# A change to a kernel

A Trainium2 kernel in Tile for eight cores. Each change is traced through the code before it is run; then its result is given, and at the end why.

## The inputs

From the reference program:

~~~python
D_MODEL = 1024
BATCH = 1
SEQ = 1024
DEPTH = 2
N_MIXERS = 4
BLOCK = 128
CONV_K = 4
ROPE_THETA = 10000.0
EPS = 1e-6
LN_EPS = 1e-5
DEEPNORM_ALPHA = (2 * DEPTH) ** 0.25
DEEPNORM_BETA = (8 * DEPTH) ** -0.25
GDN_HEADS = 8
GDN_DK = 128
GDN_DV = 128
GDN_CHUNK = 64
GDN_QK = GDN_HEADS * GDN_DK
GDN_V = GDN_HEADS * GDN_DV
GDN_CONV = 2 * GDN_QK + GDN_V
GDN_IN = GDN_CONV + GDN_V + 2 * GDN_HEADS
SWA_HEADS = 16
SWA_KV_HEADS = 2
SWA_HD = 64
SWA_WINDOW = 128
SWA_Q = SWA_HEADS * SWA_HD
SWA_KV = SWA_KV_HEADS * SWA_HD
SWA_IN = SWA_Q + 2 * SWA_KV + SWA_Q
FOX_HEADS = 16
FOX_HD = 64
FOX_W = FOX_HEADS * FOX_HD
FOX_IN = 4 * FOX_W + FOX_HEADS
MLSTM_HEADS = 8
MLSTM_DQK = 64
MLSTM_DV = 128
MLSTM_CHUNK = 64
MLSTM_QKW = MLSTM_HEADS * MLSTM_DQK
MLSTM_V = MLSTM_HEADS * MLSTM_DV
MLSTM_IN = 2 * MLSTM_QKW + 3 * MLSTM_V + 2 * MLSTM_HEADS
kernel_name = "hybrid_interleaved_gdn_swa_fox_mlstm"
~~~

The reference program's inputs, by name, type and shape, before any split over the cores:

~~~text
x: bfloat16 [1, 1024, 1024]
a_w_in: bfloat16 [1, 1024, 4112]
a_conv: bfloat16 [1, 4, 3072]
a_a_log: bfloat16 [1, 8]
a_dt_bias: bfloat16 [1, 8]
a_norm_g: bfloat16 [1, 128]
a_w_out: bfloat16 [1, 1024, 1024]
b_w_in: bfloat16 [1, 1024, 2304]
b_sinks: bfloat16 [1, 16]
b_w_out: bfloat16 [1, 1024, 1024]
c_w_in: bfloat16 [0, 1024, 4112]
c_f_bias: bfloat16 [0, 16]
c_q_norm: bfloat16 [0, 64]
c_k_norm: bfloat16 [0, 64]
c_w_out: bfloat16 [0, 1024, 1024]
d_w_in: bfloat16 [0, 1024, 4112]
d_conv: bfloat16 [0, 4, 1024]
d_gate_bias: bfloat16 [0, 16]
d_norm_g: bfloat16 [0, 128]
d_w_out: bfloat16 [0, 1024, 1024]
ln_g: bfloat16 [2, 1024]
ln_b: bfloat16 [2, 1024]
~~~

## The kernel

This version passes the check below.

~~~python
import numpy as np
import ml_dtypes
import concourse.bass as bass
from concourse import mybir
from concourse.libnrt import ArmIdentity
from concourse.kernels.custom_comms.operand import get_peer_info
BF = mybir.dt.bfloat16
F32 = mybir.dt.float32
ACT = mybir.ActivationFunctionType
ALU = mybir.AluOpType
AX = mybir.AxisListType
GROUPS = [list(range(8))]
PHYS = {ArmIdentity(k, n=128).logical: ArmIdentity(k, n=128).pa for k in range(128)}
ALPHA = float(4.0 ** 0.25)
EPS, LN_EPS = 1e-6, 1e-5
NEG = -1.0e30
def input_shard_spec():
    return {}
def _constants():
    p = np.arange(128)
    eye = np.eye(128)
    upper = (p[:, None] <= p[None, :]).astype(np.float64)
    strict_u = (p[:, None] < p[None, :]).astype(np.float64)
    lvl = []
    for l in range(7):
        s = 1 << l
        colblk = np.arange(64) // s
        lvl.append(((p[:, None] // (2 * s) == colblk[None, :]) & (p[:, None] % (2 * s) >= s)).astype(np.float64))
    rot = np.zeros((128, 128))
    for h in (0, 64):
        for d in range(32):
            rot[h + d + 32, h + d] = -1.0
            rot[h + d, h + d + 32] = 1.0
    ones = np.ones((128, 128))
    mats = [eye, upper, ones, strict_u, rot] + lvl
    cst = np.concatenate(mats, axis=1).astype(ml_dtypes.bfloat16)
    inv = 10000.0 ** (-np.arange(32, dtype=np.float32) / np.float32(32.0))
    pos = np.arange(1024, dtype=np.float32)
    ang = (pos[None, :] * np.tile(inv, 4).astype(np.float32)[:, None]).astype(np.float32)
    cs = np.stack([np.cos(ang), np.sin(ang)]).reshape(2, 128, 8, 128).transpose(2, 1, 0, 3)
    i = p[:, None]
    prev = np.where(p[None, :] > i, 0.0, NEG)
    cur = np.where(p[None, :] <= i, 0.0, NEG)
    mk = []
    for r in range(8):
        row = np.concatenate([np.full((128, 128), NEG) if r == 0 else prev, cur], axis=1)
        mk.append(np.concatenate([row, row], axis=1))
    cs = np.ascontiguousarray(cs.reshape(8, 128, 256)).astype(ml_dtypes.bfloat16)
    mk = np.stack(mk).astype(ml_dtypes.bfloat16)
    return cst, cs, mk
class Op:
    __slots__ = ("calls", "opts", "reads", "writes", "deps", "succ", "prio", "idx", "start", "end", "tiles", "lat", "key", "eng", "kind", "boost")
class Rec:
    POOL_OF = {"ps": 8}
    def __init__(self, nc, limits):
        self.nc, self.limits = nc, limits
        self.eng = dict(V=nc.vector, S=nc.scalar, P=nc.gpsimd, T=nc.tensor)
        self.ops = []
        self.t0 = 0.0
        self.arrive = []
        self.boost = 0.0
        self.noMerge = False
    @staticmethod
    def region(ap):
        t = ap.tensor
        size = 1
        for d in t.shape[1:]:
            size *= int(d)
        gran = 1 if size <= 64 else 16
        try:
            off = int(ap.offset)
            pats = [(int(a), int(b)) for a, b in list(ap.ap)[1:]]
        except Exception:
            return t, frozenset(range(0, (size + gran - 1) // gran))
        base = off % size
        idx = np.array([base])
        for st_, n_ in pats:
            if st_ == 0:
                continue
            idx = (idx[:, None] + np.arange(n_)[None, :] * st_).reshape(-1)
        return t, frozenset(np.unique(idx // gran).tolist())
    @staticmethod
    def is_ap(x):
        return hasattr(x, "tensor") and hasattr(x, "ap") and not hasattr(x, "mls")
    @staticmethod
    def psum(ap):
        return "PSUM" in str(ap.tensor.space) or ap.tensor.tag.startswith("ps_")
    @staticmethod
    def nfree(ap):
        n_ = 1
        for d in ap.shape[1:]:
            n_ *= int(d)
        return n_
    def cost(self, e, m, out, ins, kw):
        n_ = max([self.nfree(a) for a in ins + [out]])
        ps_ = any(self.psum(a) for a in ins + [out])
        slow = ps_ or any("float32" in str(a.dtype) for a in ins if self.nfree(a) > 1)
        if e == "T":
            return 0.006 + max(self.nfree(out), 56) * 0.00049
        if e == "V":
            if m in ("tensor_copy",):
                if ps_:
                    return 0.065 + n_ * (0.00052 if "bfloat16" in str(ins[0].dtype) else 0.00104)
                return 0.065 + n_ * 0.0003
            if m in ("tensor_reduce", "bn_stats", "reciprocal", "scalar_tensor_tensor") or slow:
                return 0.07 + n_ * 0.00104
            return 0.07 + n_ * 0.00052
        if e == "S":
            return 0.1 + n_ * 0.00078
        if m == "tensor_tensor" and kw.get("op", None) == ALU.pow:
            return 0.4 + 0.15 * n_
        if m == "tensor_copy" or m == "memset":
            return 0.06 + n_ * 0.0007
        if m == "tensor_tensor":
            return 0.08 + n_ * 0.002
        return 0.1 + n_ * 0.0038
    def add(self, opts, merge=False):
        calls = []
        reads, writes = {}, {}
        for e, m, args, kw in opts:
            names = list(args)
            out = kw.get("out", names[0] if names else None)
            ins = [a for a in list(args)[(0 if "out" in kw else 1):] if self.is_ap(a)]
            ins += [v for k_, v in kw.items() if k_ not in ("out", "accum_out") and self.is_ap(v)]
            outs_ = [out] + ([kw["accum_out"]] if kw.get("accum_out") is not None else [])
            if e == "T" and kw.get("start") is False:
                reads_extra = [out]
            else:
                reads_extra = []
            k2 = dict(kw)
            if m == "tensor_tensor" and len(args) > 3:
                k2["op"] = args[3]
            c = self.cost(e, m, out, ins, k2)
            calls.append((e, c, [(m, args, kw)]))
            if not reads and not writes:
                for a in ins + reads_extra:
                    t, r = self.region(a)
                    o_ = reads.setdefault(t.name, [t, set()])
                    o_[1].update(r)
                for a in outs_:
                    t, r = self.region(a)
                    o_ = writes.setdefault(t.name, [t, set()])
                    o_[1].update(r)
        kind = None
        for e, m, args, kw in opts:
            if e == "S" and m == "activation":
                kind = str(args[2] if len(args) > 2 else kw.get("func")).split(".")[-1]
        if merge and self.ops and not self.noMerge:
            last = self.ops[-1]
            if last.opts[0][0] == "T" and set(last.writes) == set(writes):
                e, c, cl = calls[0]
                le, lc, lcl = last.opts[0]
                last.opts[0] = (e, lc + c, lcl + cl)
                for nm, (t, r) in reads.items():
                    if nm in last.writes:
                        continue
                    last.reads.setdefault(nm, [t, set()])[1].update(r)
                for nm, (t, r) in writes.items():
                    last.writes[nm][1].update(r)
                return last
        return self.push(calls, reads, writes, kind)
    def push(self, calls, reads, writes, kind=None, lat=0.0):
        o = Op()
        o.opts, o.reads, o.writes, o.kind, o.lat = calls, reads, writes, kind, lat
        o.boost = self.boost
        o.idx = len(self.ops)
        self.ops.append(o)
        return o
    def custom(self, e, cost, fn, reads, writes, lat=0.0):
        rd, wr = {}, {}
        for src, dst in ((reads, rd), (writes, wr)):
            for a in src:
                t, r = self.region(a)
                dst.setdefault(t.name, [t, set()])[1].update(r)
        return self.push([(e, cost, [(None, fn, None)])], rd, wr, None, lat)
    def load(self, ap, t):
        o = self.custom("D", 0.0, None, [], [ap])
        o.start = t
        return o
    def run(self, start=0.0, verbose=False):
        ops = self.ops
        lastw, rds = {}, {}
        lns = [o for o in ops if o.kind == "Ln"]
        for o in ops:
            o.deps, o.succ = {}, []
            def dep(p, lat):
                if p is not o:
                    o.deps[p] = max(o.deps.get(p, 0.0), lat)
            for nm, (t, r) in o.reads.items():
                lw = lastw.get(nm, {})
                for b in r:
                    if b in lw:
                        dep(lw[b], 1.0)
            for nm, (t, r) in o.writes.items():
                lw = lastw.setdefault(nm, {})
                rr = rds.setdefault(nm, {})
                for b in r:
                    if b in lw:
                        dep(lw[b], 0.5)
                    for q in rr.get(b, ()):
                        dep(q, 0.5)
            for nm, (t, r) in o.reads.items():
                rr = rds.setdefault(nm, {})
                for b in r:
                    rr.setdefault(b, []).append(o)
            for nm, (t, r) in o.writes.items():
                for b in r:
                    lastw[nm][b] = o
                    rds[nm][b] = []
            if o.kind == "Tanh":
                for q in lns:
                    dep(q, 0.0)
        for o in ops:
            for p in o.deps:
                p.succ.append(o)
        def lat(p, o):
            if p.opts[0][0] == "T" and o.opts[0][0] == "T":
                return 0.0
            base = 0.16 if p.opts[0][0] != "T" else 0.22
            return base * (1.0 if o.deps[p] >= 0.5 else 0.0) + p.lat
        for o in reversed(ops):
            c = min(x[1] for x in o.opts)
            o.prio = c + max([s.prio + lat(o, s) for s in o.succ], default=0.0)
        users = {}
        for o in ops:
            o.tiles = []
            for d in (o.reads, o.writes):
                for nm, (t, r) in d.items():
                    tg = t.tag.rsplit("_", 2)[0] if t.tag not in self.limits else t.tag
                    for key in self.limits:
                        if t.source_name == key or tg == key or t.tag.startswith(key + "_"):
                            if nm not in [x[0] for x in o.tiles]:
                                o.tiles.append((nm, key))
                            users.setdefault(nm, set()).add(o.idx)
                            break
        left = {nm: len(u) for nm, u in users.items()}
        free = dict(self.limits)
        held = {}
        engs = {e: start for e in ("V", "S", "P", "T")}
        npred = {o: len(o.deps) for o in ops}
        ready = {}
        releases = []
        done_order = []
        pending = set(ops)
        def finish(o):
            pending.discard(o)
            done_order.append(o)
            for s in o.succ:
                npred[s] -= 1
                if npred[s] == 0:
                    ready[s] = max([q.end + lat(q, s) for q in s.deps] + [0.0])
            for nm, key in o.tiles:
                left[nm] -= 1
                held[nm] = max(held.get(nm, 0.0), o.end)
                if left[nm] == 0:
                    releases.append((held[nm] + 0.16, key))
        for o in ops:
            if npred[o] == 0:
                ready[o] = 0.0
        for o in list(ops):
            if o.opts[0][0] == "D":
                o.end = o.start
                ready.pop(o, None)
                finish(o)
        t = start
        got = set()
        while ready:
            best = None
            releases.sort()
            while releases and releases[0][0] <= t:
                free[releases.pop(0)[1]] += 1
            nxt = None
            for e in ("T", "V", "S", "P"):
                if engs[e] > t:
                    nxt = engs[e] if nxt is None else min(nxt, engs[e])
                    continue
                cand = None
                for o, rt in ready.items():
                    opt = next((x for x in o.opts if x[0] == e), None)
                    if opt is None:
                        continue
                    if rt > t:
                        nxt = rt if nxt is None else min(nxt, rt)
                        continue
                    need = {}
                    for nm, key in o.tiles:
                        if nm not in got:
                            need[key] = need.get(key, 0) + 1
                    if any(free[k_] < v for k_, v in need.items()):
                        continue
                    if any(max(engs[x[0]], t) + x[1] < t + opt[1] - 1e-9 for x in o.opts if x[0] != e):
                        continue
                    p_ = o.prio + o.boost
                    if cand is None or p_ > cand[0]:
                        cand = (p_, o, opt)
                if cand is not None:
                    best = (e, cand[1], cand[2])
                    break
            if best is None:
                if releases:
                    nxt = releases[0][0] if nxt is None else min(nxt, releases[0][0])
                if nxt is None or nxt <= t:
                    msg = [(sorted(o.writes)[:1], [k for _, k in o.tiles]) for o in ready]
                    raise RuntimeError(f"schedule stuck at {t} {free} {msg}")
                t = nxt
                continue
            e, o, opt = best
            ready.pop(o)
            for nm, key in o.tiles:
                if nm not in got:
                    got.add(nm)
                    free[key] -= 1
            o.eng, o.start, o.end = opt, t, t + opt[1]
            engs[e] = o.end
            finish(o)
        todo = sorted([o for o in ops if o.opts[0][0] != "D"], key=lambda o: (o.start, o.idx))
        end = max(o.end for o in todo)
        if verbose:
            print("SCHED end", round(end, 2), {e: round(sum(o.eng[1] for o in todo if o.eng[0] == e), 1) for e in "TVSP"})
        for o in todo:
            e, c, calls = o.eng
            for m, args, kw in calls:
                if m is None:
                    args()
                else:
                    getattr(self.eng[e], m)(*args, **kw)
        self.ops = []
        return end
class Eng:
    def __init__(self, rec, *names):
        self.rec, self.names = rec, names
    def __getattr__(self, m):
        def f(*args, **kw):
            e = self.names[0]
            return self.rec.add([(e, m, args, kw)], merge=(e == "T"))
        return f
class Any:
    def __init__(self, rec):
        self.rec = rec
    def copy(self, out, in_):
        return self.rec.add([("V", "tensor_copy", (out, in_), {}), ("S", "copy", (out, in_), {})])
    def scale(self, out, in_, s):
        return self.rec.add([("V", "tensor_scalar", (out, in_, s, None, ALU.mult), {}), ("S", "mul", (out, in_, s), {})])
    def affine(self, out, in_, scale, bias):
        return self.rec.add([
            ("V", "tensor_scalar", (out, in_, scale, bias, ALU.mult, ALU.add), {}),
            ("S", "activation", (out, in_, ACT.Identity), dict(bias=bias, scale=scale))])
    def tt(self, out, a, b, op):
        return self.rec.add([("V", "tensor_tensor", (out, a, b, op), {}), ("P", "tensor_tensor", (out, a, b, op), {})])
def kernel(tc, ins, outs):
    nc = tc.nc
    out = outs[0]
    cst_np, cs_np, mk_np = _constants()
    cst_d = nc.inline_tensor(cst_np, name="kcst")
    cs_d = nc.inline_tensor(cs_np, name="kcs")
    mk_d = nc.inline_tensor(mk_np, name="kmk")
    pid = nc.sync.partition_id()
    ppid = nc.gpsimd.partition_id()
    rec = Rec(nc, {"ps": 8, "tmpb": 8, "tmpf": 4})
    V, S, P, T, X = Eng(rec, "V"), Eng(rec, "S"), Eng(rec, "P"), Eng(rec, "T"), Any(rec)
    ENGS = {mybir.EngineType.PE, mybir.EngineType.Activation, mybir.EngineType.DVE, mybir.EngineType.Pool}
    pipe = [1.05]
    def ld(q, dst, s_, f=1.0):
        q.dma_start(dst, s_)
        pipe[0] += max(0.06, Rec.nfree(dst) * 256 / 330e3 * f)
        rec.load(dst, pipe[0] + 1.6)
    def issue(start=0.0):
        with tc.manual_schedule(engines=ENGS):
            return rec.run(start, verbose=True)
    with tc.sbuf_pool(name="sb", bufs=1) as sb, tc.psum_pool(name="ps", bufs=8) as pp:
        pool_a = tc.tile_pool(name="pa", bufs=1, side="right")
        pa = pool_a.__enter__()
        cur = [sb]
        def ps(shape=(128, 512), dt=F32):
            return pp.tile(list(shape), dt, tag="ps", name="pst")
        def tl(shape, dt, name):
            return cur[0].tile(list(shape), dt, name=name)
        def ta(shape, dt, name):
            return pa.tile(list(shape), dt, name=name)
        nc.scalar.preload_act_table_set("natural_log_exp_and_others")
        cst = tl((128, 1088), BF, "cst")
        x_all = ta((128, 8, 1024), BF, "x_all")
        wq = ta((128, 3, 8, 128), BF, "wqkv")
        wl = ta((128, 8, 16), BF, "wl")
        wz = ta((128, 8, 128), BF, "wz")
        w_in = ins["a_w_in"][0].rearrange("(k p) c -> p k c", p=128)
        xv = ins["x"][0].rearrange("(i p) c -> p i c", p=128)
        for i, n_ in ((0, 1), (1, 1), (2, 2)):
            ld(nc.sync, x_all[:, i:i + n_, :], xv[:, i:i + n_, :])
        ld(nc.scalar, cst[:, 0:384], cst_d[:, 0:384])
        convw = tl((12, 128), BF, "convw")
        hrow = tl((128, 2), BF, "hrow")
        ld(nc.sync, wl[:], w_in[:, :, 4096:4112], 4.5)
        ld(nc.sync, hrow[:, 0:1], ins["a_a_log"][0:1, bass.ds(pid, 1)].to_broadcast((128, 1)))
        ld(nc.sync, hrow[:, 1:2], ins["a_dt_bias"][0:1, bass.ds(pid, 1)].to_broadcast((128, 1)))
        ld(nc.sync, convw[:], ins["a_conv"][0].rearrange("j (s c) -> (j s) c", s=3)[:, bass.ds(pid * 128, 128)])
        ld(nc.sync, wq[:, 1], w_in[:, :, bass.ds(pid * 128 + 1024, 128)], 1.85)
        ld(nc.sync, x_all[:, 4:8, :], xv[:, 4:8, :])
        ld(nc.sync, cst[:, 384:1088], cst_d[:, 384:1088])
        for s in (0, 2):
            ld(nc.sync, wq[:, s], w_in[:, :, bass.ds(pid * 128 + s * 1024, 128)], 1.85)
        ld(nc.sync, wz[:], w_in[:, :, bass.ds(pid * 128 + 3072, 128)], 1.85)
        ng = tl((128, 128), BF, "ng")
        ld(nc.sync, ng[:], ins["a_norm_g"][0:1, :].to_broadcast((128, 128)))
        gb8 = tl((16, 128), BF, "gb8")
        ld(nc.sync, gb8[0:8, :], ins["ln_g"][0].rearrange("(k p) -> k p", p=128))
        ld(nc.sync, gb8[8:16, :], ins["ln_b"][0].rearrange("(k p) -> k p", p=128))
        wo0 = tl((128, 8, 1024), BF, "wo0")
        ld(nc.sync, wo0[:], ins["a_w_out"][0].rearrange("(k p) c -> p k c", p=128))
        x_own = tl((128, 1024), BF, "x_own")
        ld(nc.sync, x_own[:], ins["x"][0][bass.ds(pid * 128, 128), :])
        grow = [tl((128, 1024), BF, f"grow{l}") for l in range(2)]
        brow = [tl((128, 1024), BF, f"brow{l}") for l in range(2)]
        wb = tl((128, 8, 2304), BF, "wb")
        wbv = ins["b_w_in"][0].rearrange("(k p) c -> p k c", p=128)
        ld(nc.sync, wb[:, :, 1024:1280], wbv[:, :, 1024:1280])
        ld(nc.sync, wb[:, :, 0:1024], wbv[:, :, 0:1024])
        cs = tl((128, 2, 128), BF, "cs")
        ld(nc.sync, cs[:], cs_d[bass.ds(pid, 1)].rearrange("o p (t f) -> (o p) t f", t=2))
        maskb = tl((128, 512), BF, "maskb")
        ld(nc.sync, maskb[:], mk_d[bass.ds(pid, 1)].rearrange("o p f -> (o p) f"))
        sink = tl((128, 16), BF, "sink")
        ld(nc.sync, sink[:], ins["b_sinks"][0:1, :].to_broadcast((128, 16)))
        for l in range(2):
            ld(nc.sync, grow[l][:], ins["ln_g"][l:l + 1, :].to_broadcast((128, 1024)))
            ld(nc.sync, brow[l][:], ins["ln_b"][l:l + 1, :].to_broadcast((128, 1024)))
        ld(nc.sync, wb[:, :, 1280:2304], wbv[:, :, 1280:2304])
        eye, upper, ones, su, rot = [cst[:, i * 128:(i + 1) * 128] for i in range(5)]
        def lmask(l):
            return cst[:, 640 + l * 64:704 + l * 64]
        def b4(m, n=4):
            return m.unsqueeze(1).to_broadcast((128, n, 128))
        def col(v, n=4, f=128):
            return v.unsqueeze(2).to_broadcast((v.shape[0], n, f))
        mhalf = tl((128, 16), F32, "mhalf")
        P.memset(mhalf[:], -0.5)
        xT = ta((128, 8, 1024), BF, "xT")
        raw = [ta((128, 1027), BF, f"raw{s}") for s in range(3)]
        for s in range(3):
            P.memset(raw[s][:, 0:3], 0.0)
        gz = tl((128, 8, 128), BF, "gz")
        og = tl((128, 8, 128), BF, "og")
        wl2 = tl((128, 8, 2), BF, "wl2")
        for e in range(2):
            P.tensor_copy(wl2[:, :, e:e + 1], wl[:, :, bass.ds(ppid + e * 8, 1)])
        dtb = tl((128, 1), F32, "dtb")
        nega = tl((128, 1), F32, "nega")
        P.tensor_copy(dtb[:], hrow[:, 1:2])
        S.activation(nega[:], hrow[:, 0:1], ACT.Exp)
        P.tensor_scalar(nega[:], nega[:], -1.0, None, ALU.mult)
        cw = tl((128, 12), BF, "cw")
        diag = tl((128, 12, 128), BF, "diag")
        gb = tl((128, 16), F32, "gb")
        wkd = tl((128, 8, 2, 2, 64), BF, "wkd")
        ngh = tl((128, 128), BF, "ngh")
        st = dict(S=None, S32=None)
        pool_l0 = tc.tile_pool(name="pl0", bufs=1)
        p0 = pool_l0.__enter__()
        cur[0] = p0
        class Half:
            pass
        H = [Half(), Half()]
        for h in range(2):
            H[h].h, H[h].t0 = h, h * 512
        def n(z, s):
            return p0.tile([128, 4, 128], BF, name=f"{s}_{z.h}")
        def tmp(z, s):
            return p0.tile([128, 4, 128], BF, name=f"{s}_{z.h}", tag="tmpb", bufs=8)
        def tmpf(z, s):
            return p0.tile([128, 4, 128], F32, name=f"{s}_{z.h}", tag="tmpf", bufs=4)
        def small(z, s, dt=F32, w=4):
            return p0.tile([128, w], dt, name=f"{s}_{z.h}")
        def head(z):
            h = z.h
            for c in range(4):
                i = h * 4 + c
                tp = ps((128, 8, 128), BF)
                for k in range(8):
                    T.transpose(tp[:, k, :], x_all[:, i, k * 128:(k + 1) * 128], eye)
                dst = xT[:, :, i * 128:(i + 1) * 128]
                X.copy(dst[:, 0:4], tp[:, 0:4])
                X.copy(dst[:, 4:8], tp[:, 4:8])
            lp = ps((128, 4, 2))
            for c in range(4):
                i = h * 4 + c
                for k in range(8):
                    T.matmul(lp[:, c, :], lhsT=xT[:, k, i * 128:(i + 1) * 128], rhs=wl2[:, k, :], start=(k == 0), stop=(k == 7))
            al, bl = small(z, "al"), small(z, "bl")
            V.tensor_scalar(al[:], lp[:, :, 1], dtb[:], None, ALU.add)
            V.tensor_copy(bl[:], lp[:, :, 0])
            aa = small(z, "aa")
            V.scalar_tensor_tensor(aa[:], al[:], -1.0, al[:], ALU.mult, ALU.min)
            S.activation(aa[:], aa[:], ACT.Exp)
            S.activation(aa[:], aa[:], ACT.Ln, bias=1.0)
            g = small(z, "g")
            V.scalar_tensor_tensor(g[:], al[:], 0.0, aa[:], ALU.max, ALU.add)
            V.tensor_scalar(g[:], g[:], nega[:], None, ALU.mult)
            z.ghl = p0.tile([128, 2, 4], BF, name=f"ghl_{h}")
            V.tensor_copy(z.ghl[:, 0, :], g[:])
            V.tensor_tensor(z.ghl[:, 1, :], g[:], z.ghl[:, 0, :], ALU.subtract)
            beta = small(z, "beta")
            S.activation(beta[:], bl[:], ACT.Exp, scale=-1.0)
            V.tensor_scalar(beta[:], beta[:], 1.0, None, ALU.add)
            V.reciprocal(beta[:], beta[:])
            z.betab = small(z, "betab", BF)
            V.tensor_copy(z.betab[:], beta[:])
            z.nbeta, z.hbeta = small(z, "nbeta", BF), small(z, "hbeta", BF)
            V.tensor_scalar(z.nbeta[:], z.betab[:], -1.0, None, ALU.mult)
            V.tensor_scalar(z.hbeta[:], z.betab[:], 0.5, None, ALU.mult)
            cp = ps((128, 8))
            for m, lhs in ((0, upper), (1, ones)):
                for q in range(2):
                    T.matmul(cp[:, m * 4:m * 4 + 4], lhsT=lhs, rhs=z.ghl[:, q, :], start=(q == 0), stop=(q == 1))
            z.gc = small(z, "gc", w=8)
            V.tensor_copy(z.gc[:], cp[:])
            ex = p0.tile([128, 3, 4], F32, name=f"ex_{h}")
            V.tensor_tensor(ex[:, 2, :], z.gc[:, 4:8], z.gc[:, 0:4], ALU.subtract)
            S.activation(ex[:, 0:2, :].rearrange("p a b -> p (a b)"), z.gc[:], ACT.Exp)
            S.activation(ex[:, 2, :], ex[:, 2, :], ACT.Exp)
            z.egc, z.egl, z.ekd = ex[:, 0, :], ex[:, 1, :], ex[:, 2, :]
            z.bek = small(z, "bek")
            V.tensor_tensor(z.bek[:], z.betab[:], z.egc, ALU.mult)
        def decay(z):
            gcb = ps((128, 4, 128))
            for c in range(4):
                for q in range(2):
                    T.matmul(gcb[:, c, :], lhsT=z.ghl[:, q, c:c + 1].to_broadcast((128, 128)), rhs=upper, start=(q == 0), stop=(q == 1))
            bp = ps((128, 4, 128))
            for c in range(4):
                T.matmul(bp[:, c, :], lhsT=z.nbeta[:, c:c + 1].to_broadcast((128, 128)), rhs=eye, start=True, stop=True)
            D = tmpf(z, "D")
            V.tensor_tensor(D[:], gcb[:], col(z.gc[:, 0:4]), ALU.subtract)
            S.activation(D[:], D[:], ACT.Abs)
            Db = n(z, "Db")
            S.activation(Db[:], D[:], ACT.Exp, scale=-1.0)
            z.WT, z.WU = n(z, "WT"), n(z, "WU")
            V.tensor_tensor(z.WU[:], Db[:], bp[:], ALU.mult)
            X.tt(z.WU[:], z.WU[:], b4(su), ALU.mult)
            X.tt(z.WT[:], Db[:], b4(upper), ALU.mult)
        def proj(z, s):
            t0 = z.t0
            rp = ps()
            for k in range(8):
                T.matmul(rp[:], lhsT=wq[:, s, k, :], rhs=xT[:, k, t0:t0 + 512], start=(k == 0), stop=(k == 7))
            X.copy(raw[s][:, 3 + t0:3 + t0 + 512], rp[:])
            cvp = ps((128, 4, 128))
            for c in range(4):
                o = t0 + c * 128
                for j in range(4):
                    T.matmul(cvp[:, c, :], lhsT=raw[s][:, o + j:o + j + 128], rhs=diag[:, s * 4 + j, :], start=(j == 0), stop=(j == 3))
            th = tmp(z, f"th{s}")
            S.activation(th[:], cvp[:], ACT.Tanh, scale=0.5)
            a = n(z, f"act{s}")
            V.scalar_tensor_tensor(a[:], th[:], 1.0, cvp[:], ALU.add, ALU.mult)
            if s == 2:
                X.tt(z.uwr[:, :, 0, :], a[:], col(z.hbeta[:]), ALU.mult)
                return
            sq = tmp(z, f"sq{s}")
            X.tt(sq[:], a[:], a[:], ALU.mult)
            ss = small(z, f"ss{s}")
            V.tensor_reduce(ss[:], sq[:], AX.X, ALU.add)
            sc = 1.0 if s == 1 else 128.0
            V.tensor_scalar(ss[:], ss[:], sc, 4.0 * EPS * sc, ALU.mult, ALU.add)
            rn = small(z, f"rn{s}")
            P.tensor_tensor(rn[:], ss[:], mhalf[:, 0:4], ALU.pow)
            b_ = tmp(z, f"nb{s}")
            X.tt(b_[:], a[:], col(rn[:]), ALU.mult)
            t_ = n(z, f"nT{s}")
            tp = ps((128, 4, 128), BF)
            for c in range(4):
                T.transpose(tp[:, c, :], b_[:, c, :], eye)
            if s == 1:
                X.copy(t_[:], tp[:])
                z.kT = t_
                z.uwr = p0.tile([128, 4, 2, 128], BF, name=f"uwr_{z.h}")
                z.kd = n(z, "kd")
                X.tt(z.uwr[:, :, 1, :], b_[:], col(z.bek[:]), ALU.mult)
                X.tt(z.kd[:], b_[:], col(z.ekd), ALU.mult)
            else:
                X.copy(t_[:], tp[:])
                z.qT = t_
                z.qd = n(z, "qd")
                X.tt(z.qd[:], b_[:], col(z.egc), ALU.mult)
        def gates_z(z):
            zp = ps((128, 4, 128))
            for c in range(4):
                i = z.h * 4 + c
                for k in range(8):
                    T.matmul(zp[:, c, :], lhsT=xT[:, k, i * 128:(i + 1) * 128], rhs=wz[:, k, :], start=(k == 0), stop=(k == 7))
            th = tmp(z, "thz")
            S.activation(th[:], zp[:], ACT.Tanh, scale=0.5)
            zs = tmp(z, "zs")
            V.scalar_tensor_tensor(zs[:], th[:], 1.0, zp[:], ALU.add, ALU.mult)
            X.tt(gz[:, z.h * 4:z.h * 4 + 4, :], zs[:], b4(ngh[:]), ALU.mult)
        def qk(z):
            qp = ps((128, 4, 128))
            for c in range(4):
                T.matmul(qp[:, c, :], lhsT=z.kT[:, c, :], rhs=z.qT[:, c, :], start=True, stop=True)
            z.QK = n(z, "QK")
            V.tensor_tensor(z.QK[:], qp[:], z.WT[:], ALU.mult)
        cnt = [0]
        def mm4(pairs):
            p = ps((128, 4, 128))
            for c in range(4):
                for q, (a, b) in enumerate(pairs):
                    T.matmul(p[:, c, :], lhsT=a[:, c, :] if a is not None else eye, rhs=b[:, c, :], start=(q == 0), stop=(q == len(pairs) - 1))
            return p
        def first(t, l):
            return t[:].rearrange("p c (b two s) -> p c b two s", two=2, s=1 << l)[:, :, :, 0, :]
        def second(t, l):
            return t[:].rearrange("p c (b two s) -> p c b two s", two=2, s=1 << l)[:, :, :, 1, :]
        def comp(t, l):
            return t.rearrange("p c (b s) -> p c b s", s=1 << l)
        def inv_setup(z):
            z.Xm, z.Y = n(z, "Xm"), n(z, "Ym")
            P.tensor_copy(z.Xm[:], b4(eye))
            P.tensor_copy(z.Y[:], b4(eye))
            z.W = [n(z, f"W{l}") for l in range(7)]
            for l in range(7):
                P.memset(z.W[l][:], 0.0)
        def inverse(z):
            gp = ps((128, 4, 128))
            for c in range(4):
                T.matmul(gp[:, c, :], lhsT=z.kT[:, c, :], rhs=z.kT[:, c, :], start=True, stop=True)
            NT = n(z, "NT")
            V.tensor_tensor(NT[:], gp[:], z.WU[:], ALU.mult)
            for l in range(7):
                s = 1 << l
                W = z.W[l]
                wp = ps((128, 4, 64))
                for c in range(4):
                    T.matmul(wp[:, c, :], lhsT=NT[:, c, :], rhs=first(z.Xm, l)[:, c], start=True, stop=True)
                if l < 5:
                    V.tensor_tensor(first(W, l), comp(wp[:], l), comp(lmask(l).unsqueeze(1).to_broadcast((128, 4, 64)), l), ALU.mult)
                else:
                    for b in range(64 // s):
                        r = slice((2 * b + 1) * s, (2 * b + 2) * s)
                        X.copy(W[r, :, 2 * b * s:2 * b * s + s], wp[r, :, b * s:b * s + s])
                if l < 6:
                    xp = ps((128, 4, 64))
                    for c in range(4):
                        T.matmul(xp[:, c, :], lhsT=z.Y[:, c, :], rhs=first(W, l)[:, c], start=True, stop=True)
                yp = ps((128, 4, 64))
                for c in range(4):
                    T.matmul(yp[:, c, :], lhsT=W[:, c, :], rhs=second(z.Y, l)[:, c], start=True, stop=True)
                if l < 6:
                    V.tensor_tensor(first(z.Xm, l), first(z.Xm, l), comp(xp[:], l), ALU.add)
                V.tensor_tensor(second(z.Y, l), second(z.Y, l), comp(yp[:], l), ALU.add)
        def uw(z):
            u, nw = n(z, "u"), n(z, "nw")
            for pair in range(2):
                up = ps((128, 2, 2, 128))
                for c in range(2):
                    cc = pair * 2 + c
                    T.matmul(up[:, c].rearrange("p a b -> p (a b)"), lhsT=z.Y[:, cc, :], rhs=z.uwr[:, cc].rearrange("p a b -> p (a b)"), start=True, stop=True)
                X.copy(u[:, pair * 2:pair * 2 + 2, :], up[:, :, 0, :])
                X.scale(nw[:, pair * 2:pair * 2 + 2, :], up[:, :, 1, :], -1.0)
            At, Gt = n(z, "At"), n(z, "Gt")
            ap = mm4([(nw, z.kd)])
            X.copy(At[:], ap[:])
            gq = ps((128, 4, 128))
            for c in range(4):
                T.matmul(gq[:, c, :], lhsT=z.qd[:, c, :], rhs=eye, start=True, stop=False)
                T.matmul(gq[:, c, :], lhsT=nw[:, c, :], rhs=z.QK[:, c, :], start=False, stop=True)
            X.copy(Gt[:], gq[:])
            z.u, z.At, z.Gt = u, At, Gt
        Sbs = [tl((128, 128), BF, f"Sb{i}") for i in range(3)]
        S32s = [tl((128, 128), F32, f"S32{i}") for i in range(3)]
        osqs = [tl((128, 128), BF, f"osq{i}") for i in range(2)]
        ots = [tl((128, 128), BF, f"ot{i}") for i in range(3)]
        def scan(z):
            for c in range(4):
                i = z.h * 4 + c
                if i < 7:
                    sp = ps((128, 128))
                    T.matmul(sp[:], lhsT=z.kd[:, c, :], rhs=z.u[:, c, :], start=True, stop=(i == 0))
                    if i > 0:
                        T.matmul(sp[:], lhsT=z.At[:, c, :], rhs=st["S"][:], start=False, stop=True)
                    Sb, S32 = Sbs[i % 3], S32s[i % 3]
                    if i == 0:
                        V.tensor_copy(Sb[:], sp[:])
                        V.tensor_copy(S32[:], sp[:])
                    else:
                        V.scalar_tensor_tensor(Sb[:], st["S32"][:], z.egl[:, c:c + 1], sp[:], ALU.mult, ALU.add)
                        V.scalar_tensor_tensor(S32[:], st["S32"][:], z.egl[:, c:c + 1], sp[:], ALU.mult, ALU.add)
                op = ps((128, 128))
                T.matmul(op[:], lhsT=z.QK[:, c, :], rhs=z.u[:, c, :], start=True, stop=(i == 0))
                if i > 0:
                    T.matmul(op[:], lhsT=z.Gt[:, c, :], rhs=st["S"][:], start=False, stop=True)
                if i < 7:
                    st["S"], st["S32"] = Sb, S32
                osq = osqs[i % 2]
                os_ = tl((128, 1), F32, f"os{i}")
                S.activation(osq[:], op[:], ACT.Square, accum_out=os_[:])
                P.tensor_scalar(os_[:], os_[:], 1.0 / 128.0, EPS, ALU.mult, ALU.add)
                P.tensor_tensor(os_[:], os_[:], mhalf[:, 0:1], ALU.pow)
                ot = ots[i % 3]
                V.scalar_tensor_tensor(ot[:], op[:], os_[:], gz[:, i, :], ALU.mult, ALU.mult)
                tp = ps((128, 128), BF)
                T.transpose(tp[:], ot[:], eye)
                X.copy(og[:, i, :], tp[:])
        head(H[0])
        cwp = ps((128, 16), BF)
        T.transpose(cwp[:, 0:12], convw[:], eye[0:12, 0:12])
        V.tensor_copy(cw[:], cwp[:, 0:12])
        for s in (1, 0, 2):
            X.tt(diag[:, s * 4:s * 4 + 4, :], b4(eye), col(cw[:].rearrange("p (j s) -> p s j", s=3)[:, s, :]), ALU.mult)
        head(H[1])
        proj(H[0], 1)
        proj(H[1], 1)
        decay(H[0])
        decay(H[1])
        P.tensor_scalar(ngh[:], ng[:], 0.5, None, ALU.mult)
        for h in range(2):
            inv_setup(H[h])
        for h in range(2):
            inverse(H[h])
        for h in range(2):
            proj(H[h], 0)
            proj(H[h], 2)
            qk(H[h])
            gates_z(H[h])
        uw(H[0])
        scan(H[0])
        uw(H[1])
        scan(H[1])
        for g in range(2):
            for e in range(2):
                P.tensor_copy(wkd[:, :, g, e, :], wb[:, :, 1024 + g * 64:1088 + g * 64])
        gbp = ps((128, 16), BF)
        T.transpose(gbp[:], gb8[:], eye[0:16, 0:16])
        V.tensor_copy(gb[:], gbp[:])
        t_end = issue()
        pool_l0.__exit__(None, None, None)
        pool_a.__exit__(None, None, None)
        pool_b = tc.tile_pool(name="pb", bufs=1, side="right", reuse_waits="tile")
        pb = pool_b.__enter__()
        wo1 = pb.tile([128, 8, 1024], BF, name="wo1")
        nc.sync.dma_start(wo1[:], ins["b_w_out"][0].rearrange("(k p) c -> p k c", p=128))
        gat = pb.tile([128, 8, 1024], BF, name="gat")
        pool_l1 = tc.tile_pool(name="pl1", bufs=1, reuse_waits="tile")
        cur[0] = pool_l1.__enter__()
        oR = tl((128, 8, 128), BF, "oR")
        kvb = tl((128, 2, 3, 128), BF, "kvb")
        nc.gpsimd.memset(gat[:], 0.0)
        xch = tc.collective(replica_groups=GROUPS, shared_outs=[oR[:], kvb[:, 0], gat[:]], sems=9)
        cc = xch.__enter__()
        inc = cc.remote_dma_broadcast_einops(oR[:], og[:], remote_sem=cc.sems[0], rearrange="R p S f -> S p R f")
        cc.wait_inc(cc.sems[0], inc, acquire=[oR[:]])
        def outproj_ln(lhs, wo, resid, scale, l):
            r = tl((128, 2, 512), F32, f"r{l}")
            stats = tl((128, 2, 6), F32, f"stats{l}")
            for b in range(2):
                yp = ps()
                for k in range(8):
                    T.matmul(yp[:], lhsT=lhs[:, k, :], rhs=wo[:, k, b * 512:(b + 1) * 512], start=(k == 0), stop=(k == 7))
                V.scalar_tensor_tensor(r[:, b, :], resid[:, b * 512:(b + 1) * 512], scale, yp[:], ALU.mult, ALU.add)
                V.bn_stats(stats[:, b, :], r[:, b, :])
            mv = tl((128, 2), F32, f"mv{l}")
            V.bn_aggr(mv[:], stats[:].rearrange("p a b -> p (a b)"))
            rs = tl((128, 1), F32, f"rs{l}")
            V.tensor_scalar(rs[:], mv[:, 1:2], LN_EPS, None, ALU.add)
            P.tensor_tensor(rs[:], rs[:], mhalf[:, 0:1], ALU.pow)
            nb = tl((128, 1), F32, f"nb{l}")
            V.tensor_scalar(nb[:], mv[:, 0:1], rs[:], -1.0, ALU.mult, ALU.mult)
            return r, nb, rs
        r0, nb0, rs0 = outproj_ln(oR, wo0, x_own, ALPHA, 0)
        xh = tl((128, 1024), BF, "xh")
        x1T = tl((128, 8, 128), BF, "x1T")
        for b in range(4):
            X.affine(xh[:, b * 256:(b + 1) * 256], r0[:].rearrange("p a b -> p (a b)")[:, b * 256:(b + 1) * 256], rs0[:], nb0[:])
            tp = ps((128, 2, 128), BF)
            for k in range(2):
                T.transpose(tp[:, k, :], xh[:, (b * 2 + k) * 128:(b * 2 + k + 1) * 128], eye)
            for k in range(2):
                kk = b * 2 + k
                X.affine(x1T[:, kk, :], tp[:, k, :], gb[:, kk:kk + 1], gb[:, 8 + kk:9 + kk])
        x1 = tl((128, 1024), F32, "x1")
        P.tensor_tensor(x1[:], xh[:], grow[0][:], ALU.mult)
        P.tensor_tensor(x1[:], x1[:], brow[0][:], ALU.add)
        kvx = kvb[:, 1]
        kp = ps((128, 3, 128))
        for g in range(2):
            for k in range(8):
                T.matmul(kp[:, g, :], lhsT=wkd[:, k, g].rearrange("p a b -> p (a b)"), rhs=x1T[:, k, :], start=(k == 0), stop=(k == 7))
        for k in range(8):
            T.matmul(kp[:, 2, :], lhsT=x1T[:, k, :], rhs=wb[:, k, 1152:1280], start=(k == 0), stop=(k == 7))
        X.scale(kvx[:, 2, :], kp[:, 2, :], 0.5)
        def rope(psrc, width, dst, scale, nm):
            t = tl((128, width, 128), BF, f"rp_{nm}")
            X.scale(t[:], psrc, scale)
            rp = ps((128, width, 128))
            T.matmul(rp[:].rearrange("p a b -> p (a b)"), lhsT=rot, rhs=t[:].rearrange("p a b -> p (a b)"), start=True, stop=True)
            a = tl((128, width, 128), BF, f"ra_{nm}")
            b = tl((128, width, 128), BF, f"rb_{nm}")
            X.tt(a[:], t[:], b4(cs[:, 0, :], width), ALU.mult)
            V.tensor_tensor(b[:], rp[:], b4(cs[:, 1, :], width), ALU.mult)
            X.tt(dst, a[:], b[:], ALU.add)
        rope(kp[:, 0:2, :], 2, kvx[:, 0:2, :], 1.0, "k")
        def share():
            for arm in tc.SwitchCoreId([mybir.EngineType.Pool], n=128):
                me, base = arm.logical % 8, arm.logical - arm.logical % 8
                to = get_peer_info(arm.pa, PHYS[base + (me + 1) % 8])
                cc.remote_dma(kvb[:, 0], kvb[:, 1], remote_sem=cc.sems[1], pid=to.peer_pid, routing_id=to.peer_routing_id, dma_engine_mask=to.peer_dma_mask)
                hop = get_peer_info(PHYS[base + (me + 7) % 8], arm.pa)
                cc.wait_inc(cc.sems[1], hop.peer_dma_mask.bit_count(), acquire=[kvb[:, 0]])
        rec.custom("P", 0.5, share, [kvx], [kvb[:, 0]], lat=2.5)
        qT1 = [tl((128, 2, 128), BF, f"qT1_{b}") for b in range(4)]
        sz = tl((128, 8, 128), BF, "sz")
        for b in range(4):
            qp = ps((128, 2, 128))
            for j in range(2):
                jj = b * 2 + j
                for k in range(8):
                    T.matmul(qp[:, j, :], lhsT=wb[:, k, jj * 128:(jj + 1) * 128], rhs=x1T[:, k, :], start=(k == 0), stop=(k == 7))
            rope(qp[:], 2, qT1[b][:], 0.125, f"q{b}")
        for b in range(4):
            zp = ps((128, 2, 128))
            for j in range(2):
                jj = b * 2 + j
                for k in range(8):
                    T.matmul(zp[:, j, :], lhsT=wb[:, k, 1280 + jj * 128:1280 + (jj + 1) * 128], rhs=x1T[:, k, :], start=(k == 0), stop=(k == 7))
            th = tl((128, 2, 128), BF, f"th{b}")
            S.activation(th[:], zp[:], ACT.Tanh, scale=0.5)
            V.scalar_tensor_tensor(sz[:, b * 2:b * 2 + 2, :], th[:], 1.0, zp[:], ALU.add, ALU.mult)
        ogT = tl((128, 8, 128), BF, "ogT")
        nsink = tl((128, 16), F32, "nsink")
        P.tensor_scalar(nsink[:], sink[:], -1.0, None, ALU.mult)
        for grp in range(4):
            g = grp // 2
            sps = [ps((128, 2, 256)) for _ in range(2)]
            mx = tl((128, 4), F32, f"mx{grp}")
            for e in range(2):
                po = e * 64
                T.matmul(sps[e][:].rearrange("p a b -> p (a b)"), lhsT=eye, rhs=maskb[:], start=True, stop=True)
                for q in range(2):
                    T.matmul(sps[e][:, q, :], lhsT=qT1[grp][po:po + 64, q, :], rhs=kvb[po:po + 64, :, g, :], start=False, stop=True, skip_group_check=True)
                V.tensor_reduce(mx[:].rearrange("p (q e) -> p e q", e=2)[:, e, :], sps[e][:], AX.X, ALU.max, negate=True)
            nm = tl((128, 4), F32, f"nm{grp}")
            V.tensor_tensor(nm[:], mx[:], nsink[:, grp * 4:grp * 4 + 4], ALU.min)
            dn = tl((128, 4), F32, f"dn{grp}")
            V.tensor_tensor(dn[:], sink[:, grp * 4:grp * 4 + 4], nm[:], ALU.add)
            S.activation(dn[:], dn[:], ACT.Exp)
            pe = tl((128, 4, 256), BF, f"pe{grp}")
            sm = tl((128, 4), F32, f"sm{grp}")
            for q in range(2):
                for e in range(2):
                    j = q * 2 + e
                    S.activation(pe[:, j, :], sps[e][:, q, :], ACT.Exp, bias=nm[:, j:j + 1], accum_out=sm[:, j:j + 1])
            V.tensor_tensor(dn[:], dn[:], sm[:], ALU.add)
            V.reciprocal(dn[:], dn[:])
            for j in range(4):
                V.tensor_scalar(pe[:, j, :], pe[:, j, :], dn[:, j:j + 1], None, ALU.mult)
            pT = tl((128, 4, 2, 128), BF, f"pT{grp}")
            tp = ps((128, 4, 2, 128), BF)
            for j in range(4):
                for kk in range(2):
                    T.transpose(tp[:, j, kk, :], pe[:, j, kk * 128:(kk + 1) * 128], eye)
            for q in range(2):
                X.copy(pT[:, q * 2:q * 2 + 2], tp[:, q * 2:q * 2 + 2])
            op = ps((128, 2, 128))
            for j in range(4):
                po = (j % 2) * 64
                for kk in range(2):
                    T.matmul(op[po:po + 64, j // 2, :], lhsT=kvb[:, kk, 2, g * 64:(g + 1) * 64], rhs=pT[:, j, kk, :], start=(kk == 0), stop=(kk == 1))
            V.tensor_tensor(ogT[:, grp * 2:grp * 2 + 2, :], op[:], sz[:, grp * 2:grp * 2 + 2, :], ALU.mult)
        r1, nb1, rs1 = outproj_ln(ogT, wo1, x1, ALPHA, 1)
        fin = tl((128, 1024), BF, "fin")
        t1 = tl((128, 4, 256), BF, "t1")
        for b in range(4):
            cs_ = slice(b * 256, (b + 1) * 256)
            X.affine(t1[:, b, :], r1[:].rearrange("p a b -> p (a b)")[:, cs_], rs1[:], nb1[:])
            X.tt(t1[:, b, :], t1[:, b, :], grow[1][:, cs_], ALU.mult)
            X.tt(fin[:, cs_], t1[:, b, :], brow[1][:, cs_], ALU.add)
        issue()
        for arm in tc.SwitchCoreId([mybir.EngineType.Pool], n=128):
            me, base = arm.logical % 8, arm.logical - arm.logical % 8
            if me:
                to = get_peer_info(arm.pa, PHYS[base])
                cc.remote_dma(gat[:, me, :], fin[:], remote_sem=cc.sems[me + 1], pid=to.peer_pid, routing_id=to.peer_routing_id, dma_engine_mask=to.peer_dma_mask)
            else:
                for r in range(1, 8):
                    hop = get_peer_info(PHYS[base + r], arm.pa)
                    cc.wait_inc(cc.sems[r + 1], hop.peer_dma_mask.bit_count(), acquire=[gat[:, r, :]])
        xch.__exit__(None, None, None)
        nc.sync.dma_start(out[0][0:128, :], fin[:])
        for r in range(1, 8):
            nc.sync.dma_start(out[0][r * 128:(r + 1) * 128, :], gat[:, r, :])
        pool_l1.__exit__(None, None, None)
        pool_b.__exit__(None, None, None)
~~~

## The check

Each version is built for the chip and then run in the instruction-level simulator with its race detector on. The run must end, and the outputs must be finite and agree with the reference within bounds. A version can fail by a data race, a semaphore race, a deadlock, NaN or inf, wrong values, a read of memory that it has not written, or a refusal by the build. The simulator fills memory that was never written with NaN and refuses most reads of bytes that still belong to an earlier tile. Tile gives a tile its slot at its first write; tiles of one tag take their slots in the order in which the code first writes them, while other ready work may be reordered; a deadlock over slots is found when the kernel is built.

## Change 1, to the kernel above

~~~diff
--- before.py
+++ after.py
@@ -315,10 +315,14 @@
             finish(o)
         todo = sorted([o for o in ops if o.opts[0][0] != "D"], key=lambda o: (o.start, o.idx))
         end = max(o.end for o in todo)
+        print("CRIT", max(o.prio for o in ops))
         if verbose:
             print("SCHED end", round(end, 2), {e: round(sum(o.eng[1] for o in todo if o.eng[0] == e), 1) for e in "TVSP"})
         for o in todo:
             e, c, calls = o.eng
+            nm0 = next(iter(o.writes.values()))[0].source_name if o.writes else "?"
+            slackless = o.prio
+            print("OPD", e, len(calls), round(o.start, 3), round(o.end, 3), calls[0][0], nm0, round(o.prio, 2))
             for m, args, kw in calls:
                 if m is None:
                     args()
@@ -742,7 +746,6 @@
         cur[0] = pool_l1.__enter__()
         oR = tl((128, 8, 128), BF, "oR")
         kvb = tl((128, 2, 3, 128), BF, "kvb")
-        nc.gpsimd.memset(gat[:], 0.0)
         xch = tc.collective(replica_groups=GROUPS, shared_outs=[oR[:], kvb[:, 0], gat[:]], sems=9)
         cc = xch.__enter__()
         inc = cc.remote_dma_broadcast_einops(oR[:], og[:], remote_sem=cc.sems[0], rearrange="R p S f -> S p R f")
~~~

### Trace

1. The diff, hunk by hunk.
 - Hunk 1, in `Rec.run`: `print("CRIT", ...)`, a name `nm0`, an unused `slackless`, and one `print("OPD", ...)` per emitted op. No buffer, bank or semaphore.
 - Hunk 2: removes `nc.gpsimd.memset(gat[:], 0.0)`. It touches tile `gat`, (128, 8, 1024) bf16, 16 KiB per partition in pool `pb`, one Pool instruction. Nothing else moves.

2. Could a print raise? `o.prio` is set in the `reversed(ops)` loop for every op, the "D" loads included, since their `opts` hold one cost of 0.0. `o.writes` values are `[t, set]`, so `[0]` is the tile, and `.source_name` is already read from such tiles in the `users` loop. `o.start` and `o.end` are numbers for every op in `todo`. `calls[0][0]` may be None for `share`, which prints. The emission order `for m, args, kw in calls` is unchanged. Closed.

3. Every writer of `gat` after the change. The printed ones are:
 - `tc.collective(... shared_outs=[oR[:], kvb[:, 0], gat[:]], sems=9)` names it, but carries no data;
 - `cc.remote_dma(gat[:, me, :], fin[:], remote_sem=cc.sems[me + 1], ...)`, issued under `if me:` towards `PHYS[base]`.
 The destination is always core 0 of the group. me = 1 fills row 1 of core 0 with sems[2]; me = 4 fills row 4 with sems[5]; me = 7 fills row 7 with sems[8]. Nine semaphores, indices 0 to 8: sems[0] for `oR`, sems[1] for `kvb`, 2 to 8 for `gat`. Counts agree.

4. Does core 0 lose anything? It waits in the `else` arm, r = 1 to 7, `cc.wait_inc(cc.sems[r + 1], hop.peer_dma_mask.bit_count(), acquire=[gat[:, r, :]])`, and then `out[0][r * 128:(r + 1) * 128, :]` is read from `gat[:, r, :]`. Each row it reads was received. Row 0 is never read, because rows 0:128 come from `fin`. Core 0 is complete without the memset.

5. Does `gat` still get a place, and do peers wait until its old bytes are free? `oR` has no write before the collective in this code and is a shared output too, so a shared output alone suffices to place that tile there. `gat` now takes the same form. Its region, on the right side, was held by `pa` (x_all, wq, xT, raw); `pb` is opened with `reuse_waits="tile"`, as is `pl1`, where `oR` lies. How the collective announces readiness is not in the printed lines; no fault is claimed from it.

6. Did the removed Pool instruction carry an order others needed? It incremented no printed semaphore, and no printed wait names it. The broadcast that follows reads `og` and writes `oR`, not `gat`. Closed, apart from the bytes themselves.

7. Who writes `gat` on cores 1 to 7? Trace me = 1: the arm sends `fin` and nothing else. No core sends to core 1's `gat`, as `to` is always `PHYS[base]`. The wait and `acquire` are only in the `else` arm. me = 4 and me = 7 are the same. The removed memset was thus the only data written to these seven copies.

8. Are those copies read there? The last lines stand outside the switch: `for r in range(1, 8): nc.sync.dma_start(out[0][r * 128:(r + 1) * 128, :], gat[:, r, :])`. Every core executes them. On core 1, r = 1 reads 2 KiB per partition that no instruction wrote as `gat`; r = 4 and r = 7 do likewise. Before the change those reads returned zeros.

9. What is in those bytes? `pa` holds x_all 16384, wq 6144, wl 256, wz 2048, xT 16384 and three raw of 2054 bytes, about 47 KB per partition; `pb` holds wo1 and gat, 32 KiB, on the same side. `gat` therefore probably lies on bytes `pa` tiles once wrote. They still belong to an earlier tile, or hold the NaN fill where nothing ever wrote them. Either way the first fault is the read itself on a core other than 0; NaN in that core's output would be the later sight of it.

10. Weighing. The prints are harmless and core 0's gather is whole. The unwritten read on cores 1 to 7 occurs on every schedule, since no writer exists. A pass would need these cores' reads to go unchecked, which the stated check does not suggest. The forecast is a refused read of bytes not written as `gat`, with NaN in an output as the second possibility.

Verdict before the run: it reads memory that it has not written, or goes out of bounds (chance of passing: 10 in 100).

### Result

The version read memory that it had not written, or went out of bounds.

~~~text
concourse.bass_interp.WorkerFailure: Worker process crashed during simulation: 2 (exit code 1), 3 (exit code 1), 4 (exit code 1), 5 (exit code 1), 6 (exit code 1), 7 (exit code 1), 8 (exit code 1)
Worker 2 raised RuntimeError: Attempt to read data for sbuf tensor gat_1321 (id: 164) accessed memory that's potentially conflicting with
- xT_157 (line 383, id: 26)
(The other workers' errors are in this exception's `raised`, and on stderr.)
~~~

## Trying a fix

Steps 7, 8 and 9 found this fault: workers 2 to 8, likely cores 1 to 7, fail, and worker 2 names `gat_1321` read over bytes of `xT_157`. The repair tried here keeps those cores from reading `gat`, while core 0 still does.

~~~diff
--- before.py
+++ after.py
@@ -886,8 +886,8 @@
                     hop = get_peer_info(PHYS[base + r], arm.pa)
                     cc.wait_inc(cc.sems[r + 1], hop.peer_dma_mask.bit_count(), acquire=[gat[:, r, :]])
+            for r in range(1, 8):
+                nc.gpsimd.dma_start(out[0][r * 128:(r + 1) * 128, :], gat[:, r, :] if me == 0 else fin[:])
         xch.__exit__(None, None, None)
         nc.sync.dma_start(out[0][0:128, :], fin[:])
-        for r in range(1, 8):
-            nc.sync.dma_start(out[0][r * 128:(r + 1) * 128, :], gat[:, r, :])
         pool_l1.__exit__(None, None, None)
         pool_b.__exit__(None, None, None)
~~~

Only core 0's arm now reads `gat`, and each read waits for that arm's announced count on its row. The other arms fill the same output rows from `fin`, which is written and finite. New risks are seven ordinary Pool DMAs in every arm and their accounting at the join. A comparison of the other cores' rows is unlikely, as they held zeros in the passing version. These risks weigh less than the closed fault. Chance of passing: 80 in 100.

The patched version passed the check.

The run confirms that no read of unwritten `gat` is left once only core 0's arm reads it; the patched version was not run on a chip. The patch cures the fault without the early memset. It gives up the row DMAs on the sync queue, and the other cores' rows now hold copies of `fin`, not zeros. Clearing `gat` in the `if me:` arm is another place, untested.

## Why change 1 failed

For most reads, the row stores here among them, a core may read its copy of a tile only where something wrote that copy, be it the core's own instruction or a peer's send; a send to `PHYS[base]` writes the tile of core 0 alone. The rule comes from the check, which refuses bytes that still belong to an earlier tile. Before the change, `nc.gpsimd.memset(gat[:], 0.0)` made the bytes `gat`'s own on every core.

On a chip such a DMA would copy leftover bytes into rows 128 onward of those cores' `out`. Whether that hurts depends on whether anyone uses those cores' outputs; the zeros passed there before, so likely nobody does.

The trace in hindsight. Steps 7 and 8 decided it, and both hold. Step 9 named both possibilities, earlier tile or NaN; the message settles the first. Its sum recounts: 16384 + 6144 + 256 + 2048 + 16384 + 3 × 2054 is 47378 bytes, and `pb` holds 32768. Its placement was a stated guess, which the message confirms.

Step 5 rested on unseen collective code and claimed no fault. The patched version passes with `gat` given no local write, so core 0's copy does not need the memset in order to receive its rows, as step 4 said.

To carry over. When an initialising write to a gather buffer is removed, list for each core who still writes it and who reads it: a read outside the core switch runs also on cores that receive nothing.
